# A change to a kernel

A Trainium2 kernel in Tile. Each change is traced through the code before it is run; then its result is given, and at the end why.

## The inputs

From the reference program:

~~~python
D_MODEL = 2048
BATCH = 1
SEQ = 512
DEPTH = 1
DEC_BATCH = 8
DEC_SEQ = 4
PAST_LEN = 1024
PAGE_SIZE = 128
N_BRANCH = 4
BRANCH_W = D_MODEL // N_BRANCH
CHUNK = 128
A_GROUPS = 4
A_GDIM = BRANCH_W // A_GROUPS
CONV_W = 31
H_C = 4
HD = BRANCH_W // H_C
Q_BLOCK = 128
FORGET_BIAS = 3.0
N_MEM = 256
H_M = 4
HD_M = BRANCH_W // H_M
IN_COLS = 12 * BRANCH_W + H_C + N_BRANCH * D_MODEL
ALPHA = (2 * DEPTH) ** 0.25
BETA = (8 * DEPTH) ** -0.25
LN_EPS = 1e-5
kernel_name = 'hybrid_gated_fox_gmlp_conv_step'
_first_inputs = setup_inputs
_narrow_inputs = setup_inputs
~~~

The reference program's inputs, by name, type and shape:

~~~text
x_prompt: float32 [1, 512, 2048]
x_sample: float32 [8, 4, 2048]
mem_prompt: float32 [1, 256, 2048]
cache_k: float32 [1, 80, 128, 4, 128]
cache_v: float32 [1, 80, 128, 4, 128]
cache_logf: float32 [1, 80, 128, 4]
cache_mem_k: float32 [1, 8, 256, 4, 128]
cache_mem_v: float32 [1, 8, 256, 4, 128]
state_conv: float32 [1, 8, 30, 512]
page_table: int32 [8, 8]
w_in: float32 [1, 2048, 14340]
w_mem_k: float32 [1, 2048, 512]
w_mem_v: float32 [1, 2048, 512]
ln_v_g: float32 [1, 512]
ln_v_b: float32 [1, 512]
w_s: float32 [1, 4, 128, 128]
b_s: float32 [1, 4, 128]
w_dw: float32 [1, 31, 512]
b_dw: float32 [1, 512]
ln_c_g: float32 [1, 512]
ln_c_b: float32 [1, 512]
w_pw: float32 [1, 512, 512]
b_pw: float32 [1, 512]
b_f: float32 [1, 4]
w_branch: float32 [1, 4, 512, 2048]
w_out: float32 [1, 2048, 2048]
ln_g: float32 [1, 2048]
ln_b: float32 [1, 2048]
~~~

## The kernel

This version passes the check below. Parts that the changes do not touch are left out, as marked.

~~~python
from contextlib import ExitStack
import concourse.bass as bass
import concourse.tile as tile
from concourse import mybir
from concourse._compat import with_exitstack
F32 = mybir.dt.float32
F32R = mybir.dt.float32r
I32 = mybir.dt.int32
AF = mybir.ActivationFunctionType
ALU = mybir.AluOpType
AX = mybir.AxisListType
D = 2048
BW = 512
KT = D // 128
HALF = 272
NB = 8
NPG = 8
EPS = 1e-5
ALPHA = 2.0 ** 0.25
QS = 128.0 ** -0.5
NEG = -1e30
U_A, V_A, G_A, A_B, B_B, G_B, Q_C, K_C, V_C, F_C = [i * BW for i in range(10)]
G_C = F_C + 4
Q_M = G_C + BW
G_M = Q_M + BW
GATE = G_M + BW
class Side:
    def __init__(self):
        self.q = ([], [])
        self.post = []
    def add(self, gen, chain):
        self.q[chain].append(gen)
        return gen
    def later(self, f):
        self.post.append(f)
    def flush(self):
        while self.post:
            self.post.pop(0)()
    def _run(self, c):
        try:
            return next(self.q[c][0])
        except StopIteration:
            self.q[c].pop(0)
    def step(self, n):
        n = list(n)
        for i in range(max(n)):
            for c in range(2):
                if i < n[c] and self.q[c] and self._run(c):
                    n[c] = 0
    def finish(self, *gens):
        for g in gens:
            for c in range(2):
                while g in self.q[c]:
                    self._run(c)
                    self.flush()
class Piece:
    def __init__(self, **kw):
        self.steps = (2, 1)
        self.after = None
        self.evac = None
        self.__dict__.update(kw)
@with_exitstack
def hybrid_step(ctx: ExitStack, tc: tile.TileContext, I, O):
    nc = tc.nc
    V, S, G, T, SP = nc.vector, nc.scalar, nc.gpsimd, nc.tensor, nc.sync
    const = ctx.enter_context(tc.tile_pool(name="const", bufs=1))
    big = ctx.enter_context(tc.tile_pool(name="big", bufs=1))
    acc_p = ctx.enter_context(tc.tile_pool(name="acc", bufs=4, space=bass.MemoryType.PSUM))
    ps_p = ctx.enter_context(tc.tile_pool(name="ps", bufs=4, space=bass.MemoryType.PSUM))
    cnt = [0]
    def nm(p):
        cnt[0] += 1
        return f"{p}{cnt[0]}"
    def slot(shape, dt=F32, n="slot"):
        return big.tile(shape, dt, tag="slot", bufs=17, name=nm(n))
    def kt_t(shape, dt=F32, n="kt"):
        return big.tile(shape, dt, tag="kt", bufs=3, name=nm(n))
    def s2(shape, dt=F32, n="s2"):
        return big.tile(shape, dt, tag="s2", bufs=4, name=nm(n))
    def st(shape, dt=F32, n="st"):
        return big.tile(shape, dt, tag="st", bufs=8, name=nm(n))
    def ps():
        return ps_p.tile([128, 512], F32, tag="ps", name=nm("ps"))
    def accb():
        return acc_p.tile([128, 512], F32, tag="acc", name=nm("acc"))
    def ct(shape, dt=F32, n="c"):
        return const.tile(shape, dt, name=nm(n))
    w_in = I["w_in"][0]
    w_branch = I["w_branch"][0]
    w_out = I["w_out"][0]
    xp = I["x_prompt"][0]
    xs = I["x_sample"].rearrange("b t c -> (b t) c")
    memp = I["mem_prompt"][0]
    ck = I["cache_k"][0].rearrange("n p h d -> (n p) (h d)")
    cv = I["cache_v"][0].rearrange("n p h d -> (n p) (h d)")
    clf = I["cache_logf"][0].rearrange("n p h -> n (p h)")
    cmk = I["cache_mem_k"][0]
    cmv = I["cache_mem_v"][0]
    side = Side()
    ident = ct([128, 128], n="ident")
    caus = ct([128, 128], n="caus")
    blku = ct([32, 32], n="blku")
    expd = ct([32, 128], n="expd")
    mnew = ct([128, 32], n="mnew")
    mhead = ct([128, 4], n="mhead")
    vsC = ct([64, 512], n="vsC")[32:64]
    ncr = ct([128, 256], F32R, n="ncr")
    nsel = ct([128, 2, 4], F32R, n="nsel")
    idx = big.tile([128, 64], I32, tag="ph", bufs=1, name="idx")
    stats = ct([128, 40], n="stats")
    bf8 = ct([8, 1], n="bf8")
    eps = ct([128, 1], n="eps")
    lf = ct([128, 5, 4], n="lf")
    cq = ct([128, 4, 4], n="cq")
    def tri(out, n, sign, op, fill):
        G.affine_select(out=out, in_=out, pattern=[[sign, n]], base=0, channel_multiplier=-sign,
                        compare_op=op, fill=fill)
    def consts_first():
        G.memset(ident, 0.0)
        G.affine_select(out=ident, in_=ident, pattern=[[-1, 128]], base=0, channel_multiplier=1,
                        compare_op=ALU.not_equal, fill=1.0)
    def consts_rest():
        pf = st([128, 1], n="pf")
        G.iota(pf, pattern=[[0, 1]], base=0, channel_multiplier=1, allow_small_or_imprecise_dtypes=True)
        G.dma_start(out=idx, in_=I["page_table"].rearrange("b g -> (b g)").partition_broadcast(128))
        V.tensor_scalar(out=idx, in0=idx, scalar1=128.0, scalar2=pf, op0=ALU.mult, op1=ALU.add)
        G.memset(eps, EPS)
        V.memset(bf8, 0.0)
        G.dma_start(out=bf8[0:4], in_=I["b_f"].rearrange("o h -> h o"))
        G.memset(caus, 0.0)
        tri(caus, 128, -1, ALU.is_ge, NEG)
        G.memset(blku, 1.0)
        tri(blku, 32, 1, ALU.is_ge, 0.0)
        G.affine_select(out=blku, in_=blku, pattern=[[-4, 8], [0, 4]], base=0, channel_multiplier=1,
                        compare_op=ALU.is_ge, fill=0.0)
        V.tensor_copy(out=expd.rearrange("p (h y) -> p h y", h=4), in_=blku.unsqueeze(1).to_broadcast([32, 4, 32]))
        V.tensor_reduce(out=mhead, in_=ident.rearrange("p (h y) -> p h y", h=4), axis=AX.X, op=ALU.add)
        V.memset(ncr.bitcast(F32), 0.0)
        V.memset(nsel.bitcast(F32), 0.0)
        for r in range(0, 128, 32):
            V.tensor_copy(out=nsel[r:r + 32, r // 64], in_=ident[r:r + 32, r:r + 4])
    def t_mnew():
        for _ in range(6):
            yield
        b = ps()
        T.transpose(b[:, 0:32], expd, ident[0:32, 0:32])
        V.tensor_scalar(out=mnew, in0=b[:, 0:32], scalar1=-1.0, scalar2=-NEG, op0=ALU.add, op1=ALU.mult)
        yield
    def t_cconv():
        w = s2([124, 128], n="wdwr")
        G.dma_start(out=w, in_=I["w_dw"][0].rearrange("j (c p) -> (j c) p", p=128))
        c = s2([16, 128], n="cstr")
        for i, k in enumerate(("b_dw", "ln_c_g", "ln_c_b", "b_pw")):
            G.dma_start(out=c[4 * i:4 * i + 4], in_=I[k].rearrange("o (c p) -> (o c) p", p=128))
        for _ in range(4):
            yield
        b = ps()
        T.transpose(b[:, 0:124], w, ident[0:124, 0:124])
        T.transpose(b[:, 128:144], c, ident[0:16, 0:16])
        t = big.tile([128, 140], F32, tag="ph", bufs=1, name="wdwc")
        V.tensor_copy(out=t[:, 0:124], in_=b[:, 0:124])
        V.tensor_copy(out=t[:, 124:140], in_=b[:, 128:144])
        B["wdw"] = t[:, 0:124].rearrange("p (j c) -> p j c", j=31)
        B["cst"] = t[:, 124:140]
        yield
    xhl = [None] * 4
    xraw = [None] * 4
    def x_load(kg):
        a = slot([128, 4, 512], n="xr")
        b = kt_t([16, 2, 512], n="xsr")
        SP.dma_start(out=a, in_=xp[:, kg * 512:(kg + 1) * 512].rearrange("(j p) c -> p j c", p=128))
        SP.dma_start(out=b, in_=xs[:, kg * 512:(kg + 1) * 512].rearrange("(j p) c -> p j c", p=16))
        xraw[kg] = (a, b)
    def split(hi, lo, src):
        S.activation(out=hi, in_=src, func=AF.Copy)
        V.tensor_tensor(out=lo, in0=src, in1=hi.bitcast(F32), op=ALU.subtract)
    def split_later(hi, lo, src):
        S.activation(out=hi, in_=src, func=AF.Copy)
        side.later(lambda: V.tensor_tensor(out=lo, in0=src, in1=hi.bitcast(F32), op=ALU.subtract))
    def x_make(kg):
        a, b = xraw[kg]
        h = slot([128, 4, 2, HALF], F32R, n="xh")
        l = slot([128, 4, 2, HALF], F32R, n="xl")
        for k in range(4):
            for hf in range(2):
                p = ps()
                for j in range(2):
                    T.transpose(p[:, j * 128:(j + 1) * 128], a[:, 2 * hf + j, k * 128:(k + 1) * 128], ident)
                T.transpose(p[:, 256:272], b[:, hf, k * 128:(k + 1) * 128], ident[0:16, 0:16])
                split(h[:, k, hf, :], l[:, k, hf, :], p[:, 0:HALF])
        xhl[kg] = (h, l)
    pieces = []
    def std_load(p):
        p.raw = big.tile([128, 4, 256], F32, tag="raw", bufs=3, name=nm("raw"))
        SP.dma_start(out=p.raw, in_=p.src.rearrange("(k p) c -> p k c", p=128))
    def std_conv(p):
        p.w = big.tile([128, 2, 4, 256], F32R, tag="whl", bufs=3, name=nm("whl"))
        split_later(p.w[:, 0], p.w[:, 1], p.raw)
    def std_mm(p):
        mv = p.mov()
        for c in range(2):
            side.step(p.steps)
            if p.first:
                p.st[c] = [accb() for _ in p.parts]
            for k in range(4):
                for wp, mp in ((0, 0), (0, 1), (1, 0)):
                    for i, (lo, hi) in enumerate(p.parts):
                        T.matmul(out=p.st[c][i][:, 0:hi - lo], lhsT=p.w[:, wp, k, c * 128:(c + 1) * 128],
                                 rhs=mv[mp][:, k, lo:hi],
                                 start=p.first and k == 0 and wp == 0 and mp == 0,
                                 stop=p.last and k == 3 and wp == 1)
            side.flush()
        if p.last:
            p.later = evac_col(p, 0)
    def evac_col(p, c):
        return [p.fn(c, i, p.st[c][i][:, 0:hi - lo]) for i, (lo, hi) in enumerate(p.parts)]
    def std_evac(p):
        for f in p.later + evac_col(p, 1):
            if f:
                f()
    def add_pair(src, movs, fn, done=None, parts=((0, HALF), (HALF, 2 * HALF)), steps=(2, 1), after=None):
        s = {}
        n = len(movs)
        for g in range(n):
            p = Piece(src=src[g * 512:(g + 1) * 512], mov=movs[g], first=g == 0, last=g == n - 1, st=s, fn=fn,
                      load=std_load, conv=std_conv, mm=std_mm, parts=parts, steps=steps)
            if after:
                p.after = after[g]
            if p.last:
                def ev(p=p):
                    std_evac(p)
                    if done:
                        done()
                p.evac = ev
            pieces.append(p)
    def flat(hl):
        return [t.rearrange("p k x y -> p k (x y)") for t in hl]
    xmov = [lambda kg=kg: flat(xhl[kg]) for kg in range(4)]
    def add_proj(col, fn, done=None, **kw):
        for m in range(2):
            add_pair(w_in[:, col + m * 256:col + (m + 1) * 256], xmov,
                     lambda c, hf, a, m=m: fn(2 * m + c, hf, a), done if m == 1 else None, **kw)
    def tcols(j):
        return j // 2, (j % 2) * 128
    B = {}
    def blk(n):
        B[n] = slot([128, 4, 2, HALF], n=n)
        return B[n]
    def lazy(n):
        return B[n] if n in B else blk(n)
    tasks = {}
    def ev_qc(c, hf, a):
        S.activation(out=lazy("qc")[:, c, hf, :], in_=a, func=AF.Copy, scale=QS)
    def ev_kc(c, hf, a):
        V.tensor_copy(out=lazy("kc")[:, c, hf, :], in_=a)
    def ev_vc(c, hf, a):
        S.activation(out=lazy("vcT")[:, c, hf, :], in_=a, func=AF.Copy)
    def tok_major(src, j, bank):
        n = 32 if j == 4 else 128
        if j == 4:
            sm = s2([128, 4, 32], n="sm")
            G.tensor_copy(out=sm.rearrange("p c (x y) -> p c x y", x=2), in_=src[:, :, :, 256:272])
        for c in range(4):
            if j == 4:
                i = sm[:, c, :]
            else:
                hf, o = tcols(j)
                i = src[:, c, hf, o:o + 128]
            T.transpose(bank[0:n, c * 128:(c + 1) * 128], i, ident)
    def t_kout():
        for j in range(5):
            n = 32 if j == 4 else 128
            b = ps()
            tok_major(B["kc"], j, b)
            s = s2([128, 512], n="ko")
            S.activation(out=s[0:n], in_=b[0:n], func=AF.Copy)
            SP.dma_start(out=O["ks"] if j == 4 else O["kp"][j * 128:(j + 1) * 128], in_=s[0:n])
            yield
    def t_vtok():
        B["vt"] = slot([128, 4, 512], n="vt")
        for j in range(5):
            n = 32 if j == 4 else 128
            b = ps()
            tok_major(B["vcT"], j, b)
            d = vsC if j == 4 else B["vt"][:, j, :]
            V.tensor_copy(out=d, in_=b[0:n])
            SP.dma_start(out=O["vs"] if j == 4 else O["vp"][j * 128:(j + 1) * 128], in_=d)
            yield
    def f_load(p):
        p.raw = big.tile([128, 16, 4], F32, tag="raw", bufs=3, name=nm("raw"))
        SP.dma_start(out=p.raw, in_=w_in[:, F_C:F_C + 4].rearrange("(k p) c -> p k c", p=128))
    def f_conv(p):
        p.w = big.tile([128, 16, 8], F32R, tag="whl", bufs=3, name=nm("whl"))
        split(p.w[:, :, 0:4], p.w[:, :, 4:8], p.raw)
    def f_mm(p):
        p.acc = [accb(), accb()]
        for kt in range(KT):
            for mp in range(2):
                for hf in range(2):
                    T.matmul(out=p.acc[hf][0:8, 0:HALF], lhsT=p.w[:, kt, :],
                             rhs=xhl[kt // 4][mp][:, kt % 4, hf, :], start=kt == 0 and mp == 0,
                             stop=kt == KT - 1 and mp == 1)
        side.flush()
    def f_evac(p):
        zf = kt_t([8, 2, HALF], n="zf")
        for hf in range(2):
            V.tensor_scalar(out=zf[:, hf, :], in0=p.acc[hf][0:8, 0:HALF], scalar1=bf8, scalar2=None, op0=ALU.add)
        tasks["f"] = side.add(t_f(zf), 1)
    def t_f(zf):
        zs = s2([8, 2, 16], n="zs")
        V.tensor_copy(out=zs, in_=zf[:, :, 256:272])
        yield
        b = ps()
        for j in range(4):
            hf, o = tcols(j)
            T.transpose(b[:, j * 8:j * 8 + 8], zf[:, hf, o:o + 128], ident[0:8, 0:8])
        T.transpose(b[0:32, 32:40], zs.rearrange("p x y -> p (x y)"), ident[0:8, 0:8])
        z, a, e, u, l, m = [st([128, 5, 4], n="f" + k) for k in "zaeulm"]
        V.memset(z, 0.0)
        for q, r in ((128, slice(0, 4)), (32, slice(4, 5))):
# ... lines 321 to 323 left out
        yield
        V.tensor_scalar(out=a, in0=z, scalar1=-1.0, scalar2=None, op0=ALU.mult)
        V.tensor_tensor(out=a, in0=a, in1=z, op=ALU.max)
        S.activation(out=e, in_=a, func=AF.Exp, scale=-1.0)
        V.tensor_scalar(out=u, in0=e, scalar1=1.0, scalar2=None, op0=ALU.add)
        S.activation(out=l, in_=u, func=AF.Ln)
        yield
        V.tensor_scalar(out=m, in0=u, scalar1=1.0, scalar2=None, op0=ALU.is_equal)
        V.tensor_scalar(out=a, in0=u, scalar1=-1.0, scalar2=None, op0=ALU.add)
        V.tensor_tensor(out=a, in0=a, in1=m, op=ALU.add)
        V.reciprocal(out=a, in_=a)
        V.tensor_tensor(out=l, in0=l, in1=a, op=ALU.mult)
        V.tensor_tensor(out=l, in0=l, in1=m, op=ALU.add)
        V.tensor_tensor(out=l, in0=l, in1=e, op=ALU.mult)
        V.tensor_scalar(out=z, in0=z, scalar1=0.0, scalar2=None, op0=ALU.min)
        V.tensor_tensor(out=lf, in0=z, in1=l, op=ALU.subtract)
        SP.dma_start(out=O["lfp"].rearrange("(j p) h -> p j h", p=128), in_=lf[:, 0:4, :])
        SP.dma_start(out=O["lfs"], in_=lf[0:32, 4, :])
        yield
        tt = s2([128, 256], n="tri")
# ... lines 344 to 348 left out
        T.matmul(out=b[:, 0:16], lhsT=tt[:, 0:128], rhs=lv, start=True, stop=True)
        T.matmul(out=b[:, 16:32], lhsT=tt[:, 128:256], rhs=lv, start=True, stop=True)
        tot = st([128, 4, 4], n="tot")
        V.tensor_copy(out=cq.rearrange("p j h -> p (j h)"), in_=b[:, 0:16])
        V.tensor_copy(out=tot.rearrange("p j h -> p (j h)"), in_=b[:, 16:32])
# ... lines 354 to 359 left out
        for j in range(4):
            T.transpose(b[0:4, j * 128:(j + 1) * 128], cq[:, j, :], ident)
        nt = s2([4, 512], n="nt")
        V.tensor_scalar(out=nt, in0=b[0:4], scalar1=-1.0, scalar2=None, op0=ALU.mult)
        for kh in range(2):
            ni = nt[:, kh * 256:(kh + 1) * 256]
            V.tensor_copy(out=ncr[64 * kh:64 * kh + 4], in_=ni)
            nh = kt_t([4, 256], F32R, n="nh")
            V.tensor_copy(out=nh, in_=ni)
            V.tensor_tensor(out=ncr[64 * kh + 32:64 * kh + 36], in0=ni, in1=nh.bitcast(F32), op=ALU.subtract)
        yield
    def softmax(P, groups=1):
        nmx = st([128, 2], n="nmx")
        rs = st([128, 2], n="rs")
        V.tensor_reduce(out=nmx[:, 0:groups], in_=P, axis=AX.X, op=ALU.max, negate=True)
        for g in range(groups):
            S.activation(out=P[:, g], in_=P[:, g], func=AF.Exp, bias=nmx[:, g:g + 1], accum_out=rs[:, g:g + 1])
        def scale():
            V.reciprocal(out=rs[:, 0:groups], in_=rs[:, 0:groups])
            for g in range(groups):
                V.tensor_scalar(out=P[:, g], in0=P[:, g], scalar1=rs[:, g:g + 1], scalar2=None, op0=ALU.mult)
        return scale
    def t_attn_c():
# ... lines 383 to 385 left out
        def st_s(h, qt):
# ... lines 387 to 390 left out
            for kh in range(2):
                w = min(n - kh * 256, 256)
                if w > 0:
                    bb = b[:, kh * 256:kh * 256 + w]
# ... lines 395 to 397 left out
            P = s2([128, 512], n="P")
            if qt:
                V.tensor_scalar(out=P[:, 0:n - 128], in0=b[:, 0:n - 128], scalar1=cq[:, qt, h:h + 1], scalar2=None,
                                op0=ALU.add)
            V.scalar_tensor_tensor(out=P[:, n - 128:n], in0=b[:, n - 128:n], scalar=cq[:, qt, h:h + 1], in1=caus,
                                   op0=ALU.add, op1=ALU.add)
            Ps[h, qt] = (P, softmax(P[:, 0:n].rearrange("p (g n) -> p g n", g=1)))
        def st_t(h, qt):
            n = (qt + 1) * 128
            P = Ps.pop((h, qt))[0]
            b = ps()
            for i in range(qt + 1):
                T.transpose(b[:, i * 128:(i + 1) * 128], P[:, i * 128:(i + 1) * 128], ident)
            PT = s2([128, 512], n="PT")
            S.activation(out=PT[:, 0:n], in_=b[:, 0:n], func=AF.Copy)
            PTs[h, qt] = PT
        def st_v(h, qt):
            hf, o = tcols(qt)
            PT = PTs.pop((h, qt))
            b = ps()
            for i in range(qt + 1):
                T.matmul(out=b[:, 0:128], lhsT=vt[:, i, h * 128:(h + 1) * 128], rhs=PT[:, i * 128:(i + 1) * 128],
                         start=i == 0, stop=i == qt)
            V.tensor_copy(out=q[:, h, hf, o:o + 128], in_=b[:, 0:128])
# ... lines 422 to 434 left out
    PGS = ((7, 6, 5, 4, 3, 2, 1, 0), (7, 6, 5, 4))
    def t_decode(q, npg, load_k, load_v, fox):
# ... lines 437 to 441 left out
        L = kt_t([128, tot], n="L")
# ... lines 443 to 452 left out
        def qk(kt, kc, b):
            if b == 0:
                bank[0] = ps()
            for h in range(4):
                T.matmul(out=bank[0][32 * h:32 * h + 32, 0:nk], lhsT=Qz[:, b * 128 + h * 32:b * 128 + h * 32 + 32],
                         rhs=kt[:, h, :], start=b == 0, stop=b == 7)
            if b == 7:
                V.tensor_copy(out=L[:, kc * nk:(kc + 1) * nk], in_=bank[0][:, 0:nk])
# ... lines 461 to 550 left out
        PT = slot([128, npg, 8, 32], n="PTs")
# ... lines 552 to 573 left out
        def final(g, Oa):
            b = ps()
            for h in range(4):
                T.matmul(out=b[:, h * 16:(h + 1) * 16], lhsT=Oa[:, h * 128:(h + 1) * 128],
                         rhs=ident.rearrange("p (b z) -> p b z", b=4)[:, :, 4 * h:4 * h + 4], start=True, stop=not fox)
                if fox:
                    T.matmul(out=b[:, h * 16:(h + 1) * 16], lhsT=vsC[:, h * 128:(h + 1) * 128],
                             rhs=PnT[:, h * 32 + 16 * g:h * 32 + 16 * g + 16], start=False, stop=True)
            V.tensor_copy(out=q[:, :, g, 256:272], in_=b[:, 0:64].rearrange("p (h x) -> p h x", h=4))
# ... lines 583 to 602 left out
    def gpage(dst, src, b, pg):
        j = b * NPG + pg
        G.indirect_dma_start(out=dst, out_offset=None, in_=src,
                             in_offset=bass.IndirectOffsetOnAxis(ap=idx[:, j:j + 1], axis=0))
    def gather_k(kc, b):
        t = slot([128, 4, 512], n="kr")
        for pg in range(4):
            gpage(t[:, pg], ck, b, kc * 4 + pg)
        return t
    def gather_v(g, pg):
        t = slot([128, 4, 512], n="vr")
        for j in range(4):
            gpage(t[:, j], cv, 4 * g + j, pg)
        return t
    def mload_k(kc, b):
        t = slot([128, 2, 512], n="mkr")
        SP.dma_start(out=t, in_=cmk[b].rearrange("(g p) h d -> p g (h d)", p=128))
        return t
    def mload_v(g, pg):
        t = slot([128, 4, 512], n="mvr")
        SP.dma_start(out=t, in_=cmv[4 * g:4 * g + 4, pg * 128:(pg + 1) * 128].rearrange("b p h d -> p b (h d)"))
        return t
    def ev_qm(c, hf, a):
        S.activation(out=lazy("qm")[:, c, hf, :], in_=a, func=AF.Copy, scale=QS)
    mem = {}
    def m_load(p):
        p.raw = big.tile([128, 2, 512], F32, tag="raw", bufs=3, name=nm("raw"))
        SP.dma_start(out=p.raw, in_=p.src.rearrange("(k p) c -> p k c", p=128))
        if p.wi == 0:
            if p.kp == 0:
                mem["ring"] = slot([128, 4, 2, 256], n="mr")
            t = mem["ring"][:, p.kp % 4]
            SP.dma_start(out=t, in_=memp[:, p.kp * 256:(p.kp + 1) * 256].rearrange("(j p) c -> p j c", p=128))
            mem["r", p.kp] = t
    def m_conv(p):
        p.w = big.tile([128, 2, 2, 512], F32R, tag="whl", bufs=3, name=nm("whl"))
# ... lines 639 to 684 left out
    def t_attn_m():
# ... lines 686 to 688 left out
        def st_s(h, hf):
            b = ps()
            for j in range(2):
                T.matmul(out=b[:, j * 256:(j + 1) * 256], lhsT=q[:, h, hf, j * 128:(j + 1) * 128],
                         rhs=mkv[:, h * 256:(h + 1) * 256], start=True, stop=True)
            P = s2([128, 512], n="P")
            V.tensor_copy(out=P, in_=b)
            Ps[h, hf] = (P, softmax(P.rearrange("p (g n) -> p g n", g=2), 2))
        def st_t(h, hf):
            P = Ps.pop((h, hf))[0]
            b = ps()
            for m in range(2):
                for j in range(2):
                    T.transpose(b[:, (2 * m + j) * 128:(2 * m + j + 1) * 128],
                                P[:, j * 256 + m * 128:j * 256 + (m + 1) * 128], ident)
            PT = s2([128, 512], n="PT")
            S.activation(out=PT, in_=b, func=AF.Copy)
            PTs[h, hf] = PT
        def st_v(h, hf):
            PT = PTs.pop((h, hf))
            b = ps()
            for m in range(2):
                T.matmul(out=b[:, 0:256], lhsT=mkv[:, 1024 + m * 512 + h * 128:1024 + m * 512 + (h + 1) * 128],
                         rhs=PT[:, m * 256:(m + 1) * 256], start=m == 0, stop=m == 1)
            V.tensor_copy(out=q[:, h, hf, 0:256], in_=b[:, 0:256])
# ... lines 714 to 726 left out
    def ev_gate(n, br, wait=()):
        tmp = {}
        def fn(c, hf, a):
            if br not in B:
                side.finish(*[tasks[t] for t in wait])
                B[br] = (slot([128, 4, 2, HALF], F32R, n="bh"), slot([128, 4, 2, HALF], F32R, n="bl"))
            if c % 2 == 0 and hf == 0:
# ... lines 734 to 737 left out
            def rest():
                V.tensor_tensor(out=sg, in0=sg, in1=B[n][:, c, hf, :], op=ALU.mult)
                split(B[br][0][:, c, hf, :], B[br][1][:, c, hf, :], sg)
            return rest
        return fn
    hacc = [None] * 4
    def add_gates(i, br, first, afters=None):
        for m in range(8):
            sgs = {}
            def ev_sig(c, hf, a, sgs=sgs):
                if not sgs:
                    sgs[0] = kt_t([128, 2, 2, HALF], n="gs")
                S.activation(out=sgs[0][:, c, hf, :], in_=a, func=AF.Sigmoid)
            def ev_prod(c, hf, a, sgs=sgs, m=m):
                mt = 2 * m + c
                if hacc[mt // 4] is None:
                    hacc[mt // 4] = slot([128, 4, 2, HALF], n="h")
                hd = hacc[mt // 4][:, mt % 4, hf, :]
                s = sgs[0][:, c, hf, :]
                if first:
                    V.tensor_tensor(out=hd, in0=a, in1=s, op=ALU.mult)
                else:
                    V.tensor_tensor(out=s, in0=a, in1=s, op=ALU.mult)
                    G.tensor_tensor(out=hd, in0=hd, in1=s, op=ALU.add)
# ... lines 762 to 764 left out
    def ev_va(c, hf, a):
        S.activation(out=lazy("va")[:, c, hf, :], in_=a, func=AF.Gelu_apprx_tanh)
    def ev_ua(c, hf, a):
        S.activation(out=lazy("ua")[:, c, hf, :], in_=a, func=AF.Gelu_apprx_tanh)
    def t_a():
# ... lines 770 to 774 left out
        SP.dma_start(out=cA[:, 512:1024], in_=I["b_s"].rearrange("o g t -> (o g t)").partition_broadcast(128))
        SP.dma_start(out=lng, in_=I["ln_v_g"][0].partition_broadcast(128))
        SP.dma_start(out=lnb, in_=I["ln_v_b"][0].partition_broadcast(128))
        wr = s2([128, 4, 128], n="wsr")
        SP.dma_start(out=wr, in_=I["w_s"][0].rearrange("g t s -> t g s"))
# ... lines 780 to 784 left out
        mv = stats[:, 30:40].rearrange("p (j s) -> p j s", j=5)
        V.memset(mv, 1.0)
        for j in range(5):
            n = 32 if j == 4 else 128
            b = ps()
            tok_major(B["va"], j, b)
            V.bn_stats(out=stt[0:n, j], in_=b[0:n])
            S.activation(out=vs if j == 4 else vt[:, j], in_=b[0:n], func=AF.Copy)
            V.bn_aggr(out=mv[0:n, j], in_=stt[0:n, j])
            yield
        rstd = st([128, 5], n="rstd")
        S.activation(out=rstd, in_=mv[:, :, 1], func=AF.Sqrt, bias=eps)
        V.reciprocal(out=rstd, in_=rstd)
        yield
        for j in (4, 0, 1, 2, 3):
            n = 32 if j == 4 else 128
            d = vs if j == 4 else vt[:, j]
            V.tensor_scalar(out=d, in0=d, scalar1=mv[0:n, j, 0:1], scalar2=rstd[0:n, j:j + 1], op0=ALU.subtract,
                            op1=ALU.mult)
            G.tensor_tensor(out=d, in0=d, in1=lng[0:n], op=ALU.mult)
            G.tensor_tensor(out=d, in0=d, in1=lnb[0:n], op=ALU.add)
            if j == 4:
                SP.dma_start(out=O["chv"], in_=vs)
            yield
        b = ps()
        for g in range(4):
            T.transpose(b[:, g * 128:(g + 1) * 128], wr[:, g], ident)
        V.tensor_copy(out=wsT, in_=b)
        yield
        rep = s2([128, 32], n="rep")
        V.tensor_copy(out=rep.rearrange("p (b t) -> p b t", b=8), in_=ident[:, 0:4].unsqueeze(1).to_broadcast([128, 8, 4]))
        b = ps()
        T.matmul(out=b[0:32, 0:512], lhsT=rep, rhs=wsT, start=True, stop=True)
        w4 = s2([32, 4, 4], n="w4")
        V.tensor_copy(out=w4, in_=b[0:32, 0:512].rearrange("p (g t) -> p g t", g=4)[:, :, 0:4])
# ... lines 820 to 822 left out
        yield
        while "ua_done" not in B:
            yield
        u = B["ua"]
# ... lines 827 to 841 left out
        V.tensor_tensor(out=t, in0=b[:, 0:128].rearrange("p (g b t) -> p g b t", g=4, b=8),
                        in1=bsb[:, :, 0:4].unsqueeze(2).to_broadcast([128, 4, 8, 4]), op=ALU.add)
        uv = u[:, :, :, 256:272]
        V.tensor_tensor(out=uv, in0=t.rearrange("p g (x b) t -> p g x (b t)", x=2), in1=uv, op=ALU.mult)
        yield
    def ev_ab(c, hf, a):
        S.activation(out=lazy("ab")[:, c, hf, :], in_=a, func=AF.Copy)
    def ev_bb(c, hf, a):
        if "hb" not in B:
            B["hb"] = slot([128, 4, 542], n="hb")
            V.memset(B["hb"][:, :, 0:30], 0.0)
            B["hs"] = kt_t([128, 4, 8, 34], n="hs")
        sg = s2([128, HALF], n="sb")
        S.activation(out=sg, in_=a, func=AF.Sigmoid)
        ab = B["ab"][:, c, hf, :]
        V.tensor_tensor(out=B["hb"][:, c, 30 + hf * 256:30 + (hf + 1) * 256], in0=ab[:, 0:256], in1=sg[:, 0:256],
                        op=ALU.mult)
        V.tensor_tensor(out=B["hs"][:, c, 4 * hf:4 * hf + 4, 30:34],
                        in0=ab[:, 256:272].rearrange("p (b t) -> p b t", b=4),
                        in1=sg[:, 256:272].rearrange("p (b t) -> p b t", b=4), op=ALU.mult)
    def t_b():
# ... lines 863 to 865 left out
        for g in range(2):
            r = s2([120, 512], n="scr")
            SP.dma_start(out=r, in_=sc[g * 120:(g + 1) * 120])
            b = ps()
            for c in range(4):
                T.transpose(b[:, c * 128:c * 128 + 120], r[:, c * 128:(c + 1) * 128], ident[0:120, 0:120])
            for c in range(4):
                V.tensor_copy(out=hs[:, c, 4 * g:4 * g + 4, 0:30],
# ... lines 874 to 876 left out
        for c in range(4):
            T.transpose(b[0:30, c * 128:(c + 1) * 128], hb[:, c, 512:542], ident)
        o = s2([30, 512], n="cvo")
        S.activation(out=o, in_=b[0:30], func=AF.Copy)
        SP.dma_start(out=O["cvp"], in_=o)
        yield
        for g in range(2):
            b = ps()
            hc = s2([128, 4, 120], n="hc")
            for c in range(4):
                G.tensor_copy(out=hc[:, c].rearrange("p (b i) -> p b i", b=4), in_=hs[:, c, 4 * g:4 * g + 4, 4:34])
                T.transpose(b[0:120, c * 128:(c + 1) * 128], hc[:, c], ident)
            o = s2([120, 512], n="cvo")
            S.activation(out=o, in_=b[0:120], func=AF.Copy)
            SP.dma_start(out=O["cvs"].rearrange("b i c -> (b i) c")[g * 120:(g + 1) * 120], in_=o)
            yield
        y = blk("yb")
        ys = s2([128, 4, 8, 4], n="ys")
        for t in range(4):
            tmp = kt_t([128, 4, 8, 31], n="cvt")
            G.tensor_tensor(out=tmp, in0=hs[:, :, :, t:t + 31],
                            in1=wdw.rearrange("p j c -> p c j").unsqueeze(2).to_broadcast([128, 4, 8, 31]), op=ALU.mult)
            V.tensor_reduce(out=ys[:, :, :, t], in_=tmp, axis=AX.X, op=ALU.add)
            yield
        for c in range(4):
            V.tensor_scalar(out=y[:, c, :, 256:272], in0=ys[:, c].rearrange("p (x b) t -> p x (b t)", x=2),
                            scalar1=cst[:, c:c + 1], scalar2=None, op0=ALU.add)
        yield
        for c in range(4):
            yv = y[:, c, :, 0:256]
            for j in range(31):
                hv = hb[:, c, j:j + 512].rearrange("p (x t) -> p x t", x=2)
                if j == 0:
                    V.tensor_scalar(out=yv, in0=hv, scalar1=wdw[:, 0, c:c + 1], scalar2=cst[:, c:c + 1], op0=ALU.mult,
                                    op1=ALU.add)
                else:
                    V.scalar_tensor_tensor(out=yv, in0=hv, scalar=wdw[:, j, c:c + 1], in1=yv, op0=ALU.mult,
                                           op1=ALU.add)
# ... lines 915 to 920 left out
        for hf in range(2):
            yv = y[:, :, hf, :]
            b = ps()
            for c in range(4):
                T.matmul(out=b[:, 0:HALF], lhsT=jn, rhs=y[:, c, hf, :], start=c == 0, stop=c == 3)
            V.tensor_tensor(out=yv, in0=yv, in1=b[:, 0:HALF].unsqueeze(1).to_broadcast([128, 4, HALF]),
                            op=ALU.subtract)
            sq = kt_t([128, 4, HALF], n="sq")
            S.activation(out=sq, in_=yv, func=AF.Square)
            yield
            b = ps()
            for c in range(4):
                T.matmul(out=b[:, 0:HALF], lhsT=jn, rhs=sq[:, c, :], start=c == 0, stop=c == 3)
            r = s2([128, HALF], n="rs")
            S.activation(out=r, in_=b[:, 0:HALF], func=AF.Sqrt, bias=eps)
            V.reciprocal(out=r, in_=r)
            rs.append(r)
            yield
        B["yhl"] = (slot([128, 4, 2, HALF], F32R, n="yh"), slot([128, 4, 2, HALF], F32R, n="yl"))
        for hf in range(2):
            yv = y[:, :, hf, :]
            G.tensor_tensor(out=yv, in0=yv, in1=rs[hf].unsqueeze(1).to_broadcast([128, 4, HALF]), op=ALU.mult)
            for c in range(4):
                z = y[:, c, hf, :]
                s = s2([128, HALF], n="ysg")
                S.activation(out=s, in_=z, func=AF.Sigmoid, scale=cst[:, 4 + c:5 + c], bias=cst[:, 8 + c:9 + c])
                V.tensor_scalar(out=z, in0=z, scalar1=cst[:, 4 + c:5 + c], scalar2=cst[:, 8 + c:9 + c], op0=ALU.mult,
                                op1=ALU.add)
                G.tensor_tensor(out=z, in0=z, in1=s, op=ALU.mult)
                split(B["yhl"][0][:, c, hf, :], B["yhl"][1][:, c, hf, :], z)
                yield
    def ev_gb(c, hf, a):
        sg = s2([128, HALF], n="sg")
        S.activation(out=sg, in_=a, func=AF.Sigmoid)
        V.tensor_tensor(out=lazy("gb")[:, c, hf, :], in0=a, in1=sg, op=ALU.mult)
    def ev_pw(c, hf, a):
        if "brB" not in B:
            B["brB"] = (slot([128, 4, 2, HALF], F32R, n="bh"), slot([128, 4, 2, HALF], F32R, n="bl"))
        o = s2([128, HALF], n="pw")
        V.scalar_tensor_tensor(out=o, in0=a, scalar=B["cst"][:, 12 + c:13 + c], in1=B["gb"][:, c, hf, :], op0=ALU.add,
                               op1=ALU.mult)
        split(B["brB"][0][:, c, hf, :], B["brB"][1][:, c, hf, :], o)
    hhl = [None] * 4
    OPARTS = ((0, 288), (288, 544))
    def h_split(i):
        def go():
            hhl[i] = (slot([128, 4, 544], F32R, n="hh"), slot([128, 4, 544], F32R, n="hl"))
            for lo, n, hf, o in ((0, HALF, 0, 0), (HALF, 16, 1, 256), (288, 256, 1, 0)):
                split(hhl[i][0][:, :, lo:lo + n], hhl[i][1][:, :, lo:lo + n], hacc[i][:, :, hf, o:o + n])
        return go
    hmov = [lambda i=i: hhl[i] for i in range(4)]
    fin = {}
    def fin_load(g):
        fin["x", g] = [slot([128, D], n="xa") for _ in range(3 - g)]
        for j in range(2):
            SP.dma_start(out=fin["x", g][j], in_=xp[(2 * g + j) * 128:(2 * g + j + 1) * 128])
        if g == 0:
            SP.dma_start(out=fin["x", g][2][0:32], in_=xs)
            fin["g"] = slot([128, D], n="lng")
            fin["b"] = slot([128, D], n="lnb")
            SP.dma_start(out=fin["g"], in_=I["ln_g"][0].partition_broadcast(128))
            SP.dma_start(out=fin["b"], in_=I["ln_b"][0].partition_broadcast(128))
            fin["st"] = slot([128, 3, 8, 6], n="fst")
    def ev_out(g):
        def fn(c, _, a):
            if c == 0:
                fin["y"] = kt_t([128, 2, 288], n="yT")
            S.activation(out=fin["y"][:, c, 0:a.shape[1]], in_=a, func=AF.Copy)
        return fn
    def done_out(g, m):
        def go():
            fin["t", g, m] = side.add(t_out(g, m, fin["y"]), 0)
        return go
    def t_out(g, m, y):
        for j in range(3 - g):
            n = 32 if j == 2 else 128
            b = ps()
            for c in range(2):
                T.transpose(b[0:n, c * 128:(c + 1) * 128], y[:, c, j * 128:j * 128 + n], ident)
            x = fin["x", g][j][0:n, m * 256:(m + 1) * 256]
            V.scalar_tensor_tensor(out=x, in0=x, scalar=ALPHA, in1=b[0:n, 0:256], op0=ALU.mult, op1=ALU.add)
            V.bn_stats(out=fin["st"][0:n, j, m], in_=x)
            yield
        if m == 7:
            fin["t", g] = side.add(t_ln(g), 1)
    def t_ln(g):
        js = (2, 0, 1) if g == 0 else (0, 1)
        par = {}
        for j in js:
            n = 32 if j == 2 else 128
            mv = st([128, 2], n="lmv")
            r = st([128, 2], n="lr")
            V.bn_aggr(out=mv[0:n], in_=fin["st"][0:n, j])
            S.activation(out=r[0:n, 0:1], in_=mv[0:n, 1:2], func=AF.Sqrt, bias=eps[0:n])
            par[j] = (n, mv, r)
        yield
        for j in js:
            n, mv, r = par[j]
            V.reciprocal(out=r[0:n, 0:1], in_=r[0:n, 0:1])
            V.scalar_tensor_tensor(out=r[0:n, 1:2], in0=mv[0:n, 0:1], scalar=-1.0, in1=r[0:n, 0:1], op0=ALU.mult,
                                   op1=ALU.mult)
        yield
        for j in js:
            n, mv, r = par[j]
            x = fin["x", g][j]
            for q in (3, 0, 1, 2):
                w = slice(q * 512, (q + 1) * 512)
                xq, lg, lb = x[0:n, w], fin["g"][0:n, w], fin["b"][0:n, w]
                if q == 3 and j < 2:
                    S.activation(out=xq, in_=xq, func=AF.Identity, scale=r[0:n, 0:1], bias=r[0:n, 1:2])
                    G.tensor_tensor(out=xq, in0=xq, in1=lg, op=ALU.mult)
                    G.tensor_tensor(out=xq, in0=xq, in1=lb, op=ALU.add)
                else:
                    V.scalar_tensor_tensor(out=xq, in0=xq, scalar=mv[0:n, 0:1], in1=lg, op0=ALU.subtract, op1=ALU.mult)
                    V.scalar_tensor_tensor(out=xq, in0=xq, scalar=r[0:n, 0:1], in1=lb, op0=ALU.mult, op1=ALU.add)
                yield
            if j == 2:
                SP.dma_start(out=O["ys"], in_=x[0:n])
            else:
                for w in (slice(0, 1024), slice(1024, 2048)):
                    SP.dma_start(out=O["yp"][(2 * g + j) * 128:(2 * g + j + 1) * 128, w], in_=x[:, w])
            yield
    def qc_done():
        tasks["dk"] = side.add(t_decode(B["qc"], NPG, gather_k, gather_v, True), 0)
    def kc_done():
        tasks["ko"] = side.add(t_kout(), 1)
    def vc_done():
        tasks["vt"] = side.add(t_vtok(), 1)
        tasks["ac"] = side.add(t_attn_c(), 1)
    def qm_done():
        tasks["dm"] = side.add(t_decode(B["qm"], 2, mload_k, mload_v, False), 0)
    add_proj(Q_C, ev_qc, qc_done)
    fp = Piece(load=f_load, conv=f_conv, mm=f_mm)
    fp.evac = lambda: f_evac(fp)
    pieces.append(fp)
    add_proj(K_C, ev_kc, kc_done)
    add_proj(V_C, ev_vc, vc_done)
    add_proj(Q_M, ev_qm)
    for kp in range(8):
        for wi, w in enumerate(("w_mem_k", "w_mem_v")):
            p = Piece(load=m_load, conv=m_conv, mm=m_mm, wi=wi, kp=kp, src=I[w][0][kp * 256:(kp + 1) * 256])
            if kp == 7:
                p.evac = lambda p=p: m_evac(p)
            pieces.append(p)
    marks = {"qm": len(pieces) - 16}
    add_proj(V_A, ev_va, lambda: tasks.__setitem__("a", side.add(t_a(), 1)))
    add_proj(U_A, ev_ua, lambda: B.__setitem__("ua_done", 1))
    add_proj(G_C, ev_gate("qc", "brC", ("dk", "ac")))
    add_gates(2, "brC", True)
    add_proj(G_M, ev_gate("qm", "brM", ("dm", "am")))
    add_gates(3, "brM", False)
    marks["conv"] = len(pieces)
    add_proj(A_B, ev_ab)
    add_proj(B_B, ev_bb, lambda: tasks.__setitem__("b", side.add(t_b(), 1)))
    add_proj(G_A, ev_gate("ua", "brA", ("a",)))
    add_gates(0, "brA", False)
    add_proj(G_B, ev_gb)
    marks["pw"] = len(pieces)
    for m in range(2):
        add_pair(I["w_pw"][0][:, m * 256:(m + 1) * 256], [lambda: flat(B["yhl"])],
                 lambda c, hf, a, m=m: ev_pw(2 * m + c, hf, a))
    add_gates(1, "brB", False, [h_split(0), h_split(1), h_split(2), None])
    marks["out"] = len(pieces)
    for g in range(2):
        for m in range(8):
            add_pair(w_out[:, m * 256:(m + 1) * 256], hmov, ev_out(g), done_out(g, m), parts=OPARTS[g:g + 1], steps=(1, 1))
    at = {
        marks["qm"]: qm_done,
        marks["conv"]: lambda: side.add(t_cconv(), 1),
        marks["pw"]: lambda: side.finish(tasks["b"]),
        marks["out"]: h_split(3),
        marks["out"] + 1: lambda: fin_load(0),
        marks["out"] + 28: lambda: fin_load(1),
    }
    with tc.manual_schedule():
        consts_first()
        x_load(0)
        pieces[0].load(pieces[0])
        x_load(1)
        pieces[1].load(pieces[1])
        x_load(2)
        pieces[2].load(pieces[2])
        x_make(0)
        pieces[0].conv(pieces[0])
        side.flush()
        x_load(3)
        consts_rest()
        tasks["mn"] = side.add(t_mnew(), 1)
        n = len(pieces)
        nload = 3
        nconv = 1
        for i, p in enumerate(pieces):
            if i and pieces[i - 1].evac:
                pieces[i - 1].evac()
            if i in at:
                at[i]()
            while nconv <= min(i + 2, n - 1):
                pieces[nconv].conv(pieces[nconv])
                nconv += 1
                while nload < min(nconv + 2, n):
                    pieces[nload].load(pieces[nload])
                    nload += 1
            if i < 4 and i:
                x_make(i)
            p.mm(p)
            if p.after:
                p.after()
        pieces[-1].evac()
        side.finish(*side.q[0])
        side.finish(*[g for q in side.q for g in list(q)])
_INS = ["x_prompt", "x_sample", "mem_prompt", "cache_k", "cache_v", "cache_logf", "cache_mem_k", "cache_mem_v",
        "state_conv", "page_table", "w_in", "w_mem_k", "w_mem_v", "ln_v_g", "ln_v_b", "w_s", "b_s", "w_dw", "b_dw",
        "ln_c_g", "ln_c_b", "w_pw", "b_pw", "b_f", "w_branch", "w_out", "ln_g", "ln_b"]
_OUTS = [(1, 512, 2048), (8, 4, 2048),
         (1, 1, 512, 4, 128), (1, 1, 512, 4, 128), (1, 1, 512, 4), (1, 1, 30, 512),
         (1, 1, 256, 4, 128), (1, 1, 256, 4, 128),
         (1, 8, 4, 4, 128), (1, 8, 4, 4, 128), (1, 8, 4, 4), (1, 8, 30, 512), (1, 8, 4, 512)]
def kernel(**inputs):
    import numpy as _np
    import concourse.bacc as _bacc
    import concourse.tile as _tile
    from concourse import mybir as _mybir
    from concourse.bass_utils import run_bass_kernel_spmd as _run
    nc = _bacc.Bacc("TRN2", target_bir_lowering=False, num_devices=1)
    arrays, ins, outs = {}, {}, []
    for name in _INS:
        a = _np.ascontiguousarray(inputs[name])
        arrays[f"in_{name}_dram"] = a
        ins[name] = nc.dram_tensor(f"in_{name}_dram", a.shape, _mybir.dt.from_np(a.dtype), kind="ExternalInput").ap()
    for i, shape in enumerate(_OUTS):
        outs.append(nc.dram_tensor(f"out_{i}_dram", shape, _mybir.dt.float32, kind="ExternalOutput").ap())
    o = {
        "yp": outs[0][0],
        "ys": outs[1].rearrange("b t c -> (b t) c"),
        "kp": outs[2][0, 0].rearrange("t h d -> t (h d)"),
        "vp": outs[3][0, 0].rearrange("t h d -> t (h d)"),
        "lfp": outs[4][0, 0],
        "cvp": outs[5][0, 0],
        "mkp": outs[6][0, 0].rearrange("t h d -> t (h d)"),
        "mvp": outs[7][0, 0].rearrange("t h d -> t (h d)"),
# ... lines 1161 to 1168 left out
    r = _run(nc, [arrays], core_ids=[0])
    return tuple(r.results[0][f"out_{i}_dram"] for i in range(len(_OUTS)))
~~~

## The check

Each version is built for the chip and then run in the instruction-level simulator with its race detector on. The run must end, and the outputs must be finite and agree with the reference within bounds. A version can fail by a data race, a semaphore race, a deadlock, NaN or inf, wrong values, a read of memory that it has not written, or a refusal by the build. The simulator fills memory that was never written with NaN and refuses most reads of bytes that still belong to an earlier tile. Tile gives a tile its slot at its first write; tiles of one tag take their slots in the order in which the code first writes them, while other ready work may be reordered; a deadlock over slots is found when the kernel is built. The race detector takes semaphore waits and drains, with what follows from them, as order. Queue order serves between TensorE's matmuls and transposes, except in the row-tile case below; on another engine it does not order a compute instruction's write after an earlier compute instruction's read, whatever the distance. It also counts as data races, when nothing orders them, two engines on one PSUM bank and 32-partition quadrant, reads included; two matmuls from different row tiles of one tiling mode into one bank and quadrant; and two Pool instructions in which different Q7 cores both read or both write the same 16 partitions, the cores being counted from each operand's start partition. A wait on an engine's compute instruction covers its earlier compute instructions. Most reads of SBUF or PSUM bytes last written under another tensor's name are refused, padding included.

## Change 1, to the kernel above

~~~diff
--- before.py
+++ after.py
@@ -123,7 +123,6 @@
         pf = st([128, 1], n="pf")
         G.iota(pf, pattern=[[0, 1]], base=0, channel_multiplier=1, allow_small_or_imprecise_dtypes=True)
         G.dma_start(out=idx, in_=I["page_table"].rearrange("b g -> (b g)").partition_broadcast(128))
-        V.tensor_scalar(out=idx, in0=idx, scalar1=128.0, scalar2=pf, op0=ALU.mult, op1=ALU.add)
         G.memset(eps, EPS)
         V.memset(bf8, 0.0)
         G.dma_start(out=bf8[0:4], in_=I["b_f"].rearrange("o h -> h o"))
@@ -136,6 +135,7 @@
         V.tensor_copy(out=expd.rearrange("p (h y) -> p h y", h=4), in_=blku.unsqueeze(1).to_broadcast([32, 4, 32]))
         V.tensor_reduce(out=mhead, in_=ident.rearrange("p (h y) -> p h y", h=4), axis=AX.X, op=ALU.add)
         V.memset(ncr.bitcast(F32), 0.0)
+        V.tensor_scalar(out=idx, in0=idx, scalar1=128.0, scalar2=pf, op0=ALU.mult, op1=ALU.add)
         V.memset(nsel.bitcast(F32), 0.0)
         for r in range(0, 128, 32):
             V.tensor_copy(out=nsel[r:r + 32, r // 64], in_=ident[r:r + 32, r:r + 4])
@@ -164,31 +164,34 @@
         B["cst"] = t[:, 124:140]
         yield
     xhl = [None] * 4
-    xraw = [None] * 4
+    xraw, xsraw = [None] * 4, [None] * 4
     def x_load(kg):
         a = slot([128, 4, 512], n="xr")
-        b = kt_t([16, 2, 512], n="xsr")
-        SP.dma_start(out=a, in_=xp[:, kg * 512:(kg + 1) * 512].rearrange("(j p) c -> p j c", p=128))
-        SP.dma_start(out=b, in_=xs[:, kg * 512:(kg + 1) * 512].rearrange("(j p) c -> p j c", p=16))
-        xraw[kg] = (a, b)
+        w = 512 if kg else 128
+        for o in range(0, 512, w):
+            SP.dma_start(out=a[:, :, o:o + w],
+                         in_=xp[:, kg * 512 + o:kg * 512 + o + w].rearrange("(j p) c -> p j c", p=128))
+        xraw[kg] = a
+    def xs_load(kg):
+        xsraw[kg] = kt_t([16, 2, 512], n="xsr")
+        SP.dma_start(out=xsraw[kg], in_=xs[:, kg * 512:(kg + 1) * 512].rearrange("(j p) c -> p j c", p=16))
     def split(hi, lo, src):
         S.activation(out=hi, in_=src, func=AF.Copy)
         V.tensor_tensor(out=lo, in0=src, in1=hi.bitcast(F32), op=ALU.subtract)
     def split_later(hi, lo, src):
         S.activation(out=hi, in_=src, func=AF.Copy)
         side.later(lambda: V.tensor_tensor(out=lo, in0=src, in1=hi.bitcast(F32), op=ALU.subtract))
-    def x_make(kg):
-        a, b = xraw[kg]
-        h = slot([128, 4, 2, HALF], F32R, n="xh")
-        l = slot([128, 4, 2, HALF], F32R, n="xl")
-        for k in range(4):
-            for hf in range(2):
-                p = ps()
-                for j in range(2):
-                    T.transpose(p[:, j * 128:(j + 1) * 128], a[:, 2 * hf + j, k * 128:(k + 1) * 128], ident)
-                T.transpose(p[:, 256:272], b[:, hf, k * 128:(k + 1) * 128], ident[0:16, 0:16])
-                split(h[:, k, hf, :], l[:, k, hf, :], p[:, 0:HALF])
-        xhl[kg] = (h, l)
+    def x_make(kg, k):
+        a, b = xraw[kg], xsraw[kg]
+        if k == 0:
+            xhl[kg] = (slot([128, 4, 2, HALF], F32R, n="xh"), slot([128, 4, 2, HALF], F32R, n="xl"))
+        h, l = xhl[kg]
+        for hf in range(2):
+            p = ps()
+            for j in range(2):
+                T.transpose(p[:, j * 128:(j + 1) * 128], a[:, 2 * hf + j, k * 128:(k + 1) * 128], ident)
+            T.transpose(p[:, 256:272], b[:, hf, k * 128:(k + 1) * 128], ident[0:16, 0:16])
+            split(h[:, k, hf, :], l[:, k, hf, :], p[:, 0:HALF])
     pieces = []
     def std_load(p):
         p.raw = big.tile([128, 4, 256], F32, tag="raw", bufs=3, name=nm("raw"))
@@ -196,19 +199,20 @@
     def std_conv(p):
         p.w = big.tile([128, 2, 4, 256], F32R, tag="whl", bufs=3, name=nm("whl"))
         split_later(p.w[:, 0], p.w[:, 1], p.raw)
+    def mm_k(p, mv, c, k):
+        if p.first and k == 0:
+            p.st[c] = [accb() for _ in p.parts]
+        for wp, mp in ((0, 0), (0, 1), (1, 0)):
+            for i, (lo, hi) in enumerate(p.parts):
+                T.matmul(out=p.st[c][i][:, 0:hi - lo], lhsT=p.w[:, wp, k, c * 128:(c + 1) * 128],
+                         rhs=mv[mp][:, k, lo:hi], start=p.first and k == 0 and wp == 0 and mp == 0,
+                         stop=p.last and k == 3 and wp == 1)
     def std_mm(p):
         mv = p.mov()
         for c in range(2):
             side.step(p.steps)
-            if p.first:
-                p.st[c] = [accb() for _ in p.parts]
             for k in range(4):
-                for wp, mp in ((0, 0), (0, 1), (1, 0)):
-                    for i, (lo, hi) in enumerate(p.parts):
-                        T.matmul(out=p.st[c][i][:, 0:hi - lo], lhsT=p.w[:, wp, k, c * 128:(c + 1) * 128],
-                                 rhs=mv[mp][:, k, lo:hi],
-                                 start=p.first and k == 0 and wp == 0 and mp == 0,
-                                 stop=p.last and k == 3 and wp == 1)
+                mm_k(p, mv, c, k)
             side.flush()
         if p.last:
             p.later = evac_col(p, 0)
@@ -992,6 +996,7 @@
             fin["t", g, m] = side.add(t_out(g, m, fin["y"]), 0)
         return go
     def t_out(g, m, y):
+        yield 1
         for j in range(3 - g):
             n = 32 if j == 2 else 128
             b = ps()
@@ -1093,35 +1098,50 @@
         marks["out"] + 28: lambda: fin_load(1),
     }
     with tc.manual_schedule():
+        n = len(pieces)
+        nload, nconv = 0, 0
+        def load():
+            nonlocal nload
+            pieces[nload].load(pieces[nload])
+            nload += 1
+        def conv():
+            nonlocal nconv
+            pieces[nconv].conv(pieces[nconv])
+            nconv += 1
+            while nload < min(nconv + 2, n):
+                load()
         consts_first()
-        x_load(0)
-        pieces[0].load(pieces[0])
-        x_load(1)
-        pieces[1].load(pieces[1])
-        x_load(2)
-        pieces[2].load(pieces[2])
-        x_make(0)
-        pieces[0].conv(pieces[0])
+        for kg in range(3):
+            xs_load(kg)
+            x_load(kg)
+            load()
+        seq = [(i, k) for i in range(4) for k in range(4)]
+        x_make(0, 0)
+        conv()
         side.flush()
         x_load(3)
-        consts_rest()
+        for j, (i, k) in enumerate(seq):
+            if j + 1 < len(seq):
+                x_make(*seq[j + 1])
+            if k == 1:
+                conv()
+            for c in range(2):
+                mm_k(pieces[i], pieces[i].mov(), c, k)
+            side.flush()
+            if j == 2:
+                consts_rest()
+            if j == 3:
+                xs_load(3)
+        pieces[3].later = evac_col(pieces[3], 0)
         tasks["mn"] = side.add(t_mnew(), 1)
-        n = len(pieces)
-        nload = 3
-        nconv = 1
-        for i, p in enumerate(pieces):
+        for i in range(4, n):
+            p = pieces[i]
             if i and pieces[i - 1].evac:
                 pieces[i - 1].evac()
             if i in at:
                 at[i]()
             while nconv <= min(i + 2, n - 1):
-                pieces[nconv].conv(pieces[nconv])
-                nconv += 1
-                while nload < min(nconv + 2, n):
-                    pieces[nload].load(pieces[nload])
-                    nload += 1
-            if i < 4 and i:
-                x_make(i)
+                conv()
             p.mm(p)
             if p.after:
                 p.after()
~~~

### Trace

1. Inventory, in diff order.
- `consts_rest`: the in-place `V.tensor_scalar` on `idx` (tag "ph", scalar `pf`, tag "st") moves below `V.memset(ncr...)`.
- `x_load`: `xr` for kg 0 now arrives by four DMAs of [128,4,128]; `xs_load` becomes separate (tag "kt", 3 buffers).
- `x_make(kg, k)`: one k per call, two "ps" banks each, pair `xh`/`xl` created at k 0.
- `mm_k`: body of `std_mm` for one c and k, "acc" banks.
- `t_out`: a leading `yield 1`.
- Driver: pieces 0 to 3 run in 16 steps j, with `consts_rest` after j=2, `xs_load(3)` after j=3, and `t_mnew` added after them; the main loop starts at 4.

2. `idx`. The page-table DMA writes `idx` before the moved line, and `pf` is still written by the iota. Does another "st" or "ph" tile take either place in between? `consts_rest` creates no further tile of either tag, and the first gather comes after `qc_done` at piece 8. Operands are unchanged, so this closes.

3. `x_load`. For kg 0, w=128 and o = 0, 128, 256, 384, covering columns 0 to 511. Source `(j p) c -> p j c` has j=4, p=128, c=128, equal to `a[:, :, o:o+w]`. `x_make(0,k)` reads `k*128:(k+1)*128`, which is exactly piece k. For kg 1 to 3 one pass of 512 remains. The last dimension is contiguous. Nothing is left unwritten.

4. "kt" slots. xsr0, xsr1 and xsr2 fill all three. xsr3 is written after j=3 and needs xsr0 free. Its last reader is `x_make(0,3)`, issued at j=2 as `seq[3]`. xsr3 is first read by `x_make(3,0)`, at j=11. On SP, x_load(3) and load 3 (j=1) are ahead of it, and load 4 (j=5) is behind it. None of the xsr0 readers needs a later SP entry, so no cycle forms.

5. `x_make` against `mm_k`. j=0: `x_make(0,1)`, then matmuls of piece 0, k 0, whose data came from `x_make(0,0)`. j=7: `x_make(2,0)`, then piece 1, k 3. j=15: no `x_make`, then piece 3, k 3, made at j=14. `mov()` is called only after `xhl[i]` exists: `xhl[1]` is set at j=3, used at j=4. "ps" still has four banks, and each is read by one S copy and one V subtract that depends on that copy's `hi`. Every k and hf of `h` and `l` is written before its matmul.

6. Accumulation. Does interleaving c 0 and c 1 clear a partial sum? The Trainium skill's PSUM page says `first_mm` clears written-bits over the whole bank in its quadrants. Each `accb()` tile is [128,512] F32, 2048 bytes, one bank; c 0 and c 1 hold two each, four in all, equal to `bufs=4`. Start is set only at piece 0, k 0, wp 0, mp 0, once per bank. Stop falls at piece 3, k 3, wp 1. The groups do not share a bank.

7. `w` halves. `split_later` defers the lo subtraction to a flush. Piece 0: `conv()` then `side.flush()` before j=0. Piece 1: conv at j=1, flush at the end of j=1, read at j=4. Piece 4: conv at j=13, flushed there, read at i=4. "whl" slots are 0,1,2,0,1,2,0 for w0 to w6: w3 at j=9 replaces w0, whose matmuls ended at j=3; w4 at j=13 replaces w1, ended at j=7. Later w5 replaces w2 and w6 replaces w3, ended at j=11 and j=15.

8. "raw" slots. Loads 0, 1, 2 come first. Conv 0 loads nothing (nload 3 < 3 is false). Conv 1 issues load 3 over raw0, conv 2 load 4 over raw1, conv 3 load 5 over raw2, conv 4 load 6 over raw3; each old tile was flushed already. At i=4, conv 5 issues load 7 over raw4, flushed at j=13. Conv 6 then issues load 8 over raw5, whose subtraction still sits in `side.post`. Is that a cycle? SP waits at load 8 for a V subtraction issued after c 0 of piece 4. That subtraction needs the S copy of w5, which needs raw5 (loaded at j=9) and w2's release. The V entries before it need no SP entry behind load 8: in between, `side.step` only passes a bare yield of `t_mnew`. The wait is one-directional. The earlier driver had the same shape at i=0, where conv 2 issued load 4 over raw1 before its flush. From i=5 there is one conv per trip, and load 9 over raw6 follows the flush.

9. Evacuation. `pieces[3].later = evac_col(pieces[3], 0)` stands for the tail of `std_mm`. At i=4, `std_evac` adds column 1. ev_qc returns None, filtered by `if f`. Column 0 of piece 4 takes banks already read by S copies that are issued; column 1's banks are read by copies issued at the start of i=4. Pieces 0 to 2 have `evac` None and `after` None, and the smallest key in `at` is far above 4, so starting at 4 skips nothing.

10. `t_mnew`. It needs `expd`, written after j=2. It makes six bare yields, then on the seventh run writes `mnew`. Pieces 4 to 7 give 8 runs of chain 1, so `mnew` is written at piece 7, c 0, and the generator is popped on the eighth. `t_decode` is added only at i=8, so no read comes first. `bf8`, used by `f_evac` at i=9, is also written by then. t_decode's own lines are partly left out, but they run only after this.

11. `consts_rest` position. It now queues on V and G after j=2. V work behind it waits on Pool and a Pool-issued DMA, neither of which waits on PE or later V work. `ident` comes from `consts_first`, before the first transpose.

12. `t_out`. `yield 1` makes `_run` truthy, setting `n[c] = 0`; `max(n)` was taken before, so the loop ends normally. For g 0 a task takes 5 runs, against 8 chain-0 runs per pair of four pieces. So `yT` of pair m is read before pair m+1 writes another, with three "kt" buffers. For m=7, g=1, `side.finish(*side.q[0])` ignores the value and drains it; the second `finish` catches `t_ln`. `fin["st"]` column m is still written before `t_ln` is added.

13. Weighing. The riskiest new access is load 8 into raw5's slot ahead of the deferred subtraction; it closes because `side.flush()` in piece 4's `std_mm` needs nothing behind that load. No data order, bank or first read was found broken. The forecast is that this version passes, with the remaining doubt on slot allocation at i=4.

Verdict before the run: it passes the check (chance of passing: 88 in 100).

### Result

The version passed the check.

## Why change 1 passed

A near version deadlocked:

~~~text
DeadlockException: Deadlock detected!
Tile xsr30_127 (needed by I-128, InstDMACopy from kernel.py::171) is waiting for a slot of tag 'kt' of pool 'big' (bufs=3); all of that tag's slots are held by xsr16_89, xsr19_98, xsr22_104.
Tile raw53_297 (needed by I-298, InstDMACopy from kernel.py::197) is waiting for a slot of tag 'raw' of pool 'big' (bufs=3); all of that tag's slots are held by raw20_101, raw23_107, raw40_172.
If the tiles on a line above must be live at the same time, raise bufs= for their tag or give some of them another tag.
  line 1183, in kernel: with _tile.TileContext(nc) as tc:
~~~

From that version to this one:

~~~diff
--- before.py
+++ after.py
@@ -165,14 +165,15 @@
         yield
     xhl = [None] * 4
-    xraw = [None] * 4
+    xraw, xsraw = [None] * 4, [None] * 4
     def x_load(kg):
         a = slot([128, 4, 512], n="xr")
-        b = kt_t([16, 2, 512], n="xsr")
-        S.dma_start(out=b, in_=xs[:, kg * 512:(kg + 1) * 512].rearrange("(j p) c -> p j c", p=16))
         w = 512 if kg else 128
         for o in range(0, 512, w):
             SP.dma_start(out=a[:, :, o:o + w],
                          in_=xp[:, kg * 512 + o:kg * 512 + o + w].rearrange("(j p) c -> p j c", p=128))
-        xraw[kg] = (a, b)
+        xraw[kg] = a
+    def xs_load(kg):
+        xsraw[kg] = kt_t([16, 2, 512], n="xsr")
+        SP.dma_start(out=xsraw[kg], in_=xs[:, kg * 512:(kg + 1) * 512].rearrange("(j p) c -> p j c", p=16))
     def split(hi, lo, src):
         S.activation(out=hi, in_=src, func=AF.Copy)
@@ -182,5 +183,5 @@
         side.later(lambda: V.tensor_tensor(out=lo, in0=src, in1=hi.bitcast(F32), op=ALU.subtract))
     def x_make(kg, k):
-        a, b = xraw[kg]
+        a, b = xraw[kg], xsraw[kg]
         if k == 0:
             xhl[kg] = (slot([128, 4, 2, HALF], F32R, n="xh"), slot([128, 4, 2, HALF], F32R, n="xl"))
@@ -1112,4 +1113,5 @@
         consts_first()
         for kg in range(3):
+            xs_load(kg)
             x_load(kg)
             load()
@@ -1129,4 +1131,6 @@
             if j == 2:
                 consts_rest()
+            if j == 3:
+                xs_load(3)
         pieces[3].later = evac_col(pieces[3], 0)
         tasks["mn"] = side.add(t_mnew(), 1)
~~~

The tightest place is the fourth sample tile. Tag "kt" has `bufs=3`, and xsr tiles 0, 1 and 2 fill it. Tile 3 must therefore wait until the transposes of `x_make(0, 3)`, the last reads of tile 0, have ended.

In the near version `x_load(3)` put `S.dma_start(out=b, ...)` on the Activation queue right after `x_make(0, 0)` and `conv()`. The code gives the cycle:
- The DMA waits for tile 0's slot.
- `x_make(0, 3)` reuses the two "ps" banks of `x_make(0, 1)`, because `ps_p` has four and each call takes two.
- Those banks are released only after the `S.activation` copies of `x_make(0, 1)`, which stand behind the DMA on the same in-order queue.

The message names the tile and its holders: xsr30_127 at I-128, with xsr16_89, xsr19_98 and xsr22_104 holding the slots. Its second line, raw53_297, is likely a consequence: raw20_101 is freed only after its `conv()` copy and the V subtraction that needs it, and that copy is also an S instruction behind I-128.

The passing version issues the load on `SP` and calls `xs_load(3)` at `if j == 3:`, after `x_make(0, 3)` was issued at j=2. No reader of tile 0 stands behind it on SP, and its first reader, `x_make(3, 0)`, comes at j=11. Either difference alone is not run. The near version gave no program, so nothing of it reached a chip.

The trace in hindsight. The forecast was right. Step 4 decided it: three xsr tiles fill "kt", the last reader of tile 0 is issued at j=2, the new load at j=3, and no reader needs a later SP entry. It did not spell out the four-bank "ps" chain that the near version closed into a cycle.

Step 11 is false at "neither of which waits on PE": the Pool-issued `bf8` DMA follows `V.memset(bf8, 0.0)`, which stands on V behind the subtractions of `x_make(0, 3)`, and these wait on PE transposes. All are earlier work, so no cycle follows.

The pass settles the doubt of steps 8 and 13 about load 8 over raw5 before the flush. Step 10 touched left-out `t_decode` lines, but its order rests on printed ones.

To carry over. When `x_make` is cut into per-k calls and a load that reuses a full tag is placed among them, list the tile's last readers and follow their PSUM banks to the copies that free them. None of those copies may stand behind the load on its own queue.
